# A change to a kernel

A Trainium2 kernel in Tile for eight cores. Each change is traced through the code before it is run; then its result is given, and at the end why.

## The inputs

From the reference program:

~~~python
D_MODEL = 1024
BATCH = 1
SEQ = 512
DEPTH = 1
CHUNK = 64
EPS = 1e-6
ATT_HEADS = 16
ATT_KV_HEADS = 2
HEAD_DIM = 64
ATT_GROUP = ATT_HEADS // ATT_KV_HEADS
ATT_WIDTH = ATT_HEADS * HEAD_DIM
KV_WIDTH = ATT_KV_HEADS * HEAD_DIM
WINDOW = 128
WINDOW_CHUNKS = WINDOW // CHUNK
KEY_BLOCK = (WINDOW_CHUNKS + 1) * CHUNK
ROPE_DIM = HEAD_DIM // 4
ROPE_THETA = 500000.0
SG_BLOCK = 128
SG_GROUPS = 8
SG_WIDTH = 1024
SG_GROUP_WIDTH = SG_WIDTH // SG_GROUPS
N_BRANCHES = 2
IN_SIZES = [ATT_WIDTH, KV_WIDTH, KV_WIDTH, ATT_WIDTH,
            SG_WIDTH, SG_WIDTH, SG_WIDTH,
            N_BRANCHES * D_MODEL]
IN_WIDTH = int(sum(IN_SIZES))
IN_SPLITS = [int(s) for s in np.cumsum(IN_SIZES)[:-1]]
N_META = 16
D_MIX = D_MODEL
D_POOL = D_MIX // 4
POOL_WINDOWS = (2, 4, 8, 16)
POOL_GROUPS = len(POOL_WINDOWS)
POOL_GW = D_POOL // POOL_GROUPS
D_CONV = D_MIX // 4
CONV_K = 31
D_RNN = D_MIX - D_POOL - D_CONV
RG_HEADS = 8
RG_HD = D_RNN // RG_HEADS
RG_CONV_K = 4
RG_C = 8.0
def setup_float32(seed=0):
    out = dict(first_inputs(seed))
    for name, value in second_inputs(seed + 1).items():
        if name != "x":
            out[name + "_2"] = value
    return out
def setup_float32(seed=0):
    import zlib
    import numpy as np
    out = dict(_drawn_inputs(seed))
    spreads = {}
    factors = {'b_merge': 23.925,
     'att_sinks': 48.332,
     'sg_ln_g': 8.0,
     'sg_ln_b': 40.453,
     'convb_dw_b_2': 5.869,
     'convb_ln_g_2': 3.67,
     'convb_ln_b_2': 8.0,
     'rg_b_a_2': 62.499,
     'rg_b_x_2': 42.084,
     'sg_b': 3.02}
    for name, (base, spread) in spreads.items():
        noise = np.random.default_rng([zlib.crc32(name.encode()), seed]).standard_normal(out[name].shape)
        drawn = base * np.exp(spread * noise) if base else spread * noise
        out[name] = __import__('jax').numpy.asarray(drawn.astype(out[name].dtype))
    for name, factor in factors.items():
        out[name] = (out[name] * factor).astype(out[name].dtype)
    return out
def setup_inputs():
    return {k: jnp.asarray(v).astype(jnp.bfloat16) for k, v in setup_float32(0).items()}
~~~

## The kernel

This version passes the check below. Parts that the changes do not touch are left out, as marked.

~~~python
import numpy as np
import ml_dtypes
from concourse import mybir, bass
A = mybir.AluOpType
AF = mybir.ActivationFunctionType
AX = mybir.AxisListType
bf = mybir.dt.bfloat16
f32 = mybir.dt.float32
EPS = 1e-6
SH = ("core_a", "core_b", "hbm")
NB = 2
TB = 512 // NB
TT = TB // 128
NM = 16
def input_shard_spec():
    s1 = (None, SH)
    s2 = (None, None, SH)
    return {
        "att_sinks": s1, "sg_w": (None, SH, None, None), "sg_b": (None, SH, None),
        "sg_ln_g": s1, "sg_ln_b": s1, "w_att_out": s2, "w_sg_out": s2, "w_o": s2,
        "final_g": (SH,), "convb_dw_w_2": s2, "convb_dw_b_2": s1, "convb_ln_g_2": s1,
        "convb_ln_b_2": s1, "rg_conv_w_2": s2, "rg_conv_b_2": s1, "rg_b_a_2": s1,
# ... lines 23 to 53 left out
def kernel(tc, ins, outs):
    nc = tc.nc
    bfc_np, eye_np, pc_np = _tables()
    G = [list(range(8))]
# ... lines 58 to 64 left out
    ve, sc, gp, pe = nc.vector, nc.scalar, nc.gpsimd, nc.tensor
    with tc.sbuf_pool(name="sb", bufs=1) as P, tc.sbuf_pool(name="wk", bufs=2) as W, tc.psum_pool(name="psm", bufs=3) as PM, \
            tc.psum_pool(name="pss", bufs=2) as PS, tc.psum_pool(name="pst", bufs=1) as PT, tc.psum_pool(name="psg", bufs=1) as PG, tc.psum_pool(name="psw", bufs=1) as PC:
        TEMPS = ("tza", "tzs", "szs", "gu", "qb", "qt", "qr", "kb", "kt", "kr", "y1", "y2", "sq", "sqt", "a2", "ib", "mu",
                 "aa", "th", "tri", "xc", "bgr", "bt", "bv", "csq", "cg", "c2", "ct", "gg", "tb", "zc", "relu", "jk", "rd",
                 "hid", "xn", "mix", "vn", "x2", "h4", "pay", "out", "ag", "sg", "y")
        SHARE = {"wdn": "hT", "mj": "junk", "pay70": "wq", "pay71": "wkk", "pay72": "wza", "pay73": "wzs", "outp0": "wga", "outp1": "wgs"}
        def T(shape, dt, name):
            if name in SHARE or name in SHARE.values():
                return P.tile(shape, dt, name=name, tag=SHARE.get(name, name))
            base = name.split("_")[0][:-1]
            if base in TEMPS and name[-1].isdigit():
                if base == "pay":
                    base = name[:4]
                    if base not in ("pay7", "pay8", "pay6", "pay3"):
                        return P.tile(shape, dt, name=name)
                return W.tile(shape, dt, name=name, tag="xn" if base == "out" else base)
            return P.tile(shape, dt, name=name)
        def mmps():
            return PM.tile([128, 512], f32, name="mm")
        def msps():
            return PS.tile([128, 512], f32, name="ms")
# ... lines 87 to 149 left out
        for c0 in (0, 64):
# ... lines 151 to 184 left out
        late = dict(wo=wo, wo2=wo2)
        def load_late(gate):
            wup = T([128, 8, 512], bf, "wup")
            wdn = T([128, 4, 1024], bf, "wdn")
            gp.tensor_copy(wup[0:1, 0:8:2, 0:1], gate.unsqueeze(2).to_broadcast([1, 4, 1]))
            gp.tensor_copy(wdn[0:1, :, 0:1], gate.unsqueeze(2).to_broadcast([1, 4, 1]))
            for k in range(0, 8, 2):
                dma(out=wup[:, k:k + 2, :], in_=col("w_up_2")[:, k:k + 2, :])
            for k in range(4):
                dma(out=wdn[:, k, :], in_=col("w_down_2")[:, k, :])
            late["wup"] = wup
            late["wdn"] = wdn
        nhalf = T([128, 16], f32, "nhalf")
        gp.memset(nhalf[:], -0.5)
        def powm(out, in_):
            n = in_.shape[-1]
            gp.tensor_tensor(out, in_, nhalf[0:in_.shape[0], 0:n], A.pow)
# ... lines 202 to 204 left out
        def table(func, gate):
            sc.activation(dmy[0:1, 1:2], gate, func, scale=0.0)
        table(AF.Gelu, dmy[0:1, 0:1])
        zt = T([128, 512], bf, "zt")
# ... lines 209 to 218 left out
        cxh = T([128, 3 + 528], bf, "cxh")
        ve.memset(cxh[:], 0.0)
        hs = T([64, 528], f32, "hs")
        ones32 = T([64, 1], f32, "ones32")
        gp.memset(ones32[:], 1.0)
        def mkcols(src, n, name):
            t = T([128, n], f32, name)
            tp = PT.tile([128, 1024], bf, name="tp")
# ... lines 227 to 229 left out
        K = {}
        def C(i, n=1, lo=0, hi=128):
            return K["cols"][lo:hi, i:i + n]
        def prep_bias():
            colb = mkcols(rowb, 8, "colb")
            bmh = T([128, 2], f32, "bmh")
            ve.tensor_scalar(bmh[:], colb[:, 0:2], 0.5, None, A.mult)
            sinkf = T([128, 2], f32, "sinkf")
            ve.tensor_copy(sinkf[:, 0:1], sink[:])
            ve.tensor_scalar(sinkf[:, 1:2], sink[:], -1.0, None, A.mult)
            K.update(bmh=bmh, sinkf=sinkf, sgg=colb[:, 2:3])
        def dup_k():
            gp.tensor_copy(wkk[:, :, 64:128], wkk[:, :, 0:64])
        def w2_pack(cc, q):
            w2s = T([128, 8, 224], bf, "w2s")
            for o, w, lo in ((0, 64, 768), (64, 64, 1280), (128, 32, 0), (160, 32, 256), (192, 32, 512)):
                gp.tensor_copy(w2s[:, :, o:o + w], w2r[:, lo:lo + 8 * w].rearrange("p (s c) -> p s c", c=w))
            q.a2a(cc, "w2", 0, w2s[:])
            late["wi2"] = q.buf("w2", 0)
# ... lines 249 to 252 left out
        def prep_sg1():
            wT = T([128, 128], bf, "sgwT")
            tp = PT.tile([128, 1024], bf, name="tp")
            pe.transpose(tp[:, 0:128], sgw[:], identb)
            ve.tensor_copy(wT[:], tp[:, 0:128])
            gp.memset(wT[64:128, 0:64], 0.0)
            br = T([1, 128], f32, "brow")
            gp.tensor_copy(br[:], sgr[0:1, :])
            bs = T([1, 128], f32, "bsrow")
            gp.tensor_copy(bs[:], sgbr[:])
            return wT, br, bs
        def prep_sg2(sg1):
            ps = msps()
            pe.matmul(ps[0:1, 0:128], onec[:], sg1[0][:], start=True, stop=True)
            wi = T([1, 128], f32, "wirow")
            ve.tensor_copy(wi[:], ps[0:1, 0:128])
            return wi
        def prep_sg3(sg1, wi):
            wT, br, bs = sg1
            ps2 = msps()
            pe.matmul(ps2[:, 0:128], br[:], wi[:], start=True, stop=False)
            pe.matmul(ps2[:, 0:128], onrow[:], bs[:], start=False, stop=True)
            rc = T([128, 128], f32, "rconst")
            ve.tensor_copy(rc[:], ps2[:, 0:128])
            return wT, rc
        def prep_rg():
            lam = C(36, lo=0, hi=64)
            t = T([64, 6], f32, "rgt")
            ve.tensor_scalar(t[:, 0:1], lam, -1.0, None, A.mult)
            ve.tensor_tensor(t[:, 1:2], lam, t[:, 0:1], A.max)
            sc.activation(t[:, 2:3], t[:, 1:2], AF.Exp, scale=-1.0)
            sc.activation(t[:, 3:4], t[:, 2:3], AF.Ln, bias=1.0)
            return t
        def prep_rg_b(t):
            ve.scalar_tensor_tensor(t[:, 4:5], t[:, 0:1], 0.0, t[:, 3:4], A.max, A.add)
            o = T([64, 2], f32, "rgsp")
            ve.tensor_scalar(o[:, 0:1], t[:, 4:5], -4.0, None, A.mult)
            ve.tensor_scalar(o[:, 1:2], t[:, 4:5], 4.0, None, A.mult)
            return o
        acc = T([128, 4], f32, "acc")
        rst = T([128, 8], f32, "rst")
        junk = T([128, 1024], bf, "junk")
        S = [dict() for _ in range(NB)]
        NCH = TB // 64
        lnst = T([128, 4, 6], f32, "lnst")
        vgs = [T([128, 128], f32, f"vgt{t}") for t in range(4)]
        gu = T([128, 512], bf, "guall")
        def square(t):
            sc.activation(junk[:], xt[t], AF.Square, accum_out=acc[:, t:t + 1])
        def rstd_a(t):
            ve.tensor_scalar(rst[:, t:t + 1], acc[:, t:t + 1], 1.0 / 1024, EPS, A.mult, A.add)
            powm(rst[:, 4 + t:5 + t], rst[:, t:t + 1])
        def rstd_b(t):
            rd = T([128, 128], bf, f"rd{t}")
            K["rd", t] = rd
            ve.tensor_scalar(rd[:], identb, rst[:, 4 + t:5 + t], None, A.mult)
        def transp(t):
            gB = K["gcol"][:].unsqueeze(2).to_broadcast([128, 8, 128])
            for h in range(2):
                ps = mmps()
                for k in range(4):
                    kk_ = h * 4 + k
                    pe.matmul(ps[:, k * 128:(k + 1) * 128], xt[t][:, kk_ * 128:(kk_ + 1) * 128], K["rd", t][:], start=True, stop=True)
                n = 4 if (h == 0 or t < 2) else 0
                if n:
                    ve.tensor_tensor(hT[:, h * 4:h * 4 + n, t * 128:(t + 1) * 128],
                                     ps[:, 0:n * 128].rearrange("p (k n) -> p k n", k=n), gB[:, h * 4:h * 4 + n, :], A.mult)
                for k in range(n, 4):
                    kk_ = h * 4 + k
                    sc.activation(hT[:, kk_, t * 128:(t + 1) * 128], ps[:, k * 128:(k + 1) * 128], AF.Copy,
                                  scale=K["gcol"][:, kk_:kk_ + 1])
        def A_vs(t):
            ps = mmps()
            for k in range(8):
                pe.matmul(ps[:, 0:128], hT[:, k, t * 128:(t + 1) * 128], wvv[:, k, 64:192], start=k == 0, stop=k == 7)
            sc.activation(vgs[t][:], ps[:, 0:128], AF.Gelu)
            ve.bn_stats(lnst[:, t, :], vgs[t][:])
        def A_u(h):
            if h == 0:
                K["pu"] = PC.tile([128, 512], f32, name="pcv")
            sl = slice(h * 256, (h + 1) * 256)
            for k in range(8):
                pe.matmul(K["pu"][:, sl], wu_[:, k, :], hT[:, k, sl], start=k == 0, stop=k == 7)
            if h == 1:
                sc.activation(gu[:], K["pu"][:], AF.Gelu)
        def proj(w):
            ps = mmps()
            for k in range(8):
                pe.matmul(ps[:], w[:, k, :], hT[:, k, :], start=k == 0, stop=k == 7)
            return ps
# ... lines 343 to 353 left out
        def rope_q(ps, b):
            t1, t2 = rope(ps, b, "q")
            for j in range(2):
                pr = slice(64 * j, 64 * j + 64)
                ve.tensor_tensor(qbd[pr, b * NCH:(b + 1) * NCH, 64 * j:64 * j + 64],
                                 t1[pr, :].rearrange("p (c n) -> p c n", n=64),
                                 t2[pr, :].rearrange("p (c n) -> p c n", n=64), A.add)
        def rope_k(ps, b):
            t1, t2 = rope(ps, b, "k")
            ve.tensor_tensor(kk[:, b * TB:(b + 1) * TB], t1[:], t2[:], A.add)
        def A_v():
            ps = mmps()
            for t in range(4):
                for k in range(8):
                    pe.matmul(ps[:, t * 64:(t + 1) * 64], hT[:, k, t * 128:(t + 1) * 128], wvv[:, k, 0:64],
                              start=k == 0, stop=k == 7)
            sc.copy(vpad[:, :, 64:128], ps[:, 0:256].rearrange("p (t c) -> p t c", c=64))
        def gate_za_mm():
            K["pza"] = proj(wza)
# ... lines 373 to 378 left out
        def gate_zs_mm():
            K["pzs"] = proj(wzs)
        def gate_zs_ev():
            ps = K["pzs"]
            tz = T([128, 512], bf, "tzsa")
            sc.activation(tz[:], ps[:], AF.Tanh, scale=0.5)
            szs = T([128, 512], bf, "szsa")
            ve.scalar_tensor_tensor(szs[:], tz[:], 1.0, ps[:], A.add, A.mult)
            K["su"] = T([128, 512], bf, "sua")
            ve.scalar_tensor_tensor(K["su"][:], gu[:], 0.5, szs[:], A.mult, A.mult)
        def gate_mm(nm):
            K["p" + nm] = proj(wga if nm == "tga" else wgs)
        def gate_ev(nm):
            tz = T([128, 512], bf, nm + "a")
            j = 0 if nm == "tga" else 1
            sc.activation(tz[:], K["p" + nm][:], AF.Tanh, scale=0.5, bias=K["bmh"][:, j:j + 1])
            for b in range(NB):
                S[b][nm] = tz[:, b * TB:(b + 1) * TB]
        def warm(src, n):
            w = src.shape[-1]
            if src is zt:
                w = 512
            wt = PC.tile([128, 512], f32, name="pcv")
            for _ in range(n):
                pe.matmul(wt[:, 0:w], src[:, 0:128], src[:, 0:w], start=True, stop=True)
        M = [dict() for _ in range(4)]
        def at_s(m, pool):
            ps = pool.tile([128, 512], f32, name={id(PG): "pg", id(PC): "pcv", id(PM): "mm"}[id(pool)])
            wid = []
            for par in range(2):
                n = 2 * m + par
                lo = max(0, n - 2) * 64
                hi = (n + 1) * 64
                wid.append(hi - lo)
                pe.matmul(ps[:, par * 256:par * 256 + hi - lo], qbd[:, n, :], kk[:, lo:hi], start=True, stop=True)
            M[m].update(ps=ps, wid=wid)
        def at_max(m):
            ps, wid = M[m]["ps"], M[m]["wid"]
            mx = M[m]["mx"] = T([128, 8], f32, f"mx{m}")
            if m > 0:
                ve.tensor_reduce(mx[:, 0:2], ps[:].rearrange("p (a b) -> p a b", a=2)[:, :, 0:192], AX.X, A.max)
            else:
                for par in range(2):
                    ve.tensor_reduce(mx[:, par:par + 1], ps[:, par * 256:par * 256 + wid[par]], AX.X, A.max)
            ve.tensor_scalar(mx[:, 2:4], mx[:, 0:2], -0.125, K["sinkf"][:, 1:2], A.mult, A.min)
        def at_exp(m):
            ps, wid, mx = M[m]["ps"], M[m]["wid"], M[m]["mx"]
            dn = M[m]["dn"] = T([128, 6], f32, f"dn{m}")
            for par in range(2):
                n = 2 * m + par
                c0 = (64 if par else 0) if m > 0 else 128
                sc.activation(pt[:, n, c0:c0 + wid[par]], ps[:, par * 256:par * 256 + wid[par]], AF.Exp,
                              bias=mx[:, 2 + par:3 + par], scale=0.125, accum_out=dn[:, par:par + 1])
            sc.activation(mx[:, 4:6], mx[:, 2:4], AF.Exp, bias=K["sinkf"][:, 0:1])
        def at_norm(m):
            wid, mx, dn = M[m]["wid"], M[m]["mx"], M[m]["dn"]
            ve.tensor_tensor(dn[:, 2:4], dn[:, 0:2], mx[:, 4:6], A.add)
            ve.reciprocal(dn[:, 4:6], dn[:, 2:4])
            for par in range(2):
                n = 2 * m + par
                c0 = (64 if par else 0) if m > 0 else 128
                ve.tensor_scalar(pt[:, n, c0:c0 + wid[par]], pt[:, n, c0:c0 + wid[par]], dn[:, 4 + par:5 + par], None, A.mult)
        def at_tp(m):
            kts = (0, 1) if m > 0 else (1,)
            tp = M[m]["tp"] = PT.tile([128, 1024], bf, name="tp")
            for par in range(2):
                for kt in kts:
                    pe.transpose(tp[:, (par * 2 + kt) * 128:(par * 2 + kt + 1) * 128],
                                 pt[:, 2 * m + par, kt * 128:(kt + 1) * 128], identb)
        def at_ev(m):
            tp = M[m]["tp"]
            pT = M[m]["pT"] = T([128, 512], bf, f"pT{m}")
            if m > 0:
                (sc.copy if m % 2 else ve.tensor_copy)(pT[:], tp[:, 0:512])
            else:
                for par in range(2):
                    o = (par * 2 + 1) * 128
                    ve.tensor_copy(pT[:, o:o + 128], tp[:, o:o + 128])
        def at_o(m):
            b = m // 2
            mi = m % 2
            if mi == 0:
                S[b]["op"] = msps()
            pT = M[m]["pT"]
            kts = (0, 1) if m > 0 else (1,)
            for par in range(2):
                dst = S[b]["op"][:, (mi * 2 + par) * 64:(mi * 2 + par + 1) * 64]
                cnt = 0
                tot = 2 * len(kts)
                for kt in kts:
                    for j in range(2):
                        vs = vpad[:, m - 1 + kt, 64:192] if j == 0 else vpad[:, m - 1 + kt, 0:128]
                        o = (par * 2 + kt) * 128 + j * 64
                        pe.matmul(dst, vs, pT[:, o:o + 64], start=cnt == 0, stop=cnt == tot - 1)
                        cnt += 1
        def at_send(b, cc, q):
            ag = T([128, TB], bf, f"ag{b}")
            ve.scalar_tensor_tensor(ag[:], S[b]["op"][:, 0:TB], 0.5, K["sza"][:, b * TB:(b + 1) * TB], A.mult, A.mult)
            q.send(cc, "ag", b, ag[:])
        def ln_stat(q):
            g = q.buf("ln", 0)
            mv = T([128, 4, 2], f32, "mv")
            for t in range(4):
                ve.bn_aggr(mv[:, t, :], g[:].rearrange("p r (a c) -> p r a c", c=6)[:, :, t, :])
            vr = T([128, 8], f32, "vr")
            ve.tensor_scalar(vr[:, 0:4], mv[:, :, 1], EPS, None, A.add)
            powm(vr[:, 4:8], vr[:, 0:4])
            K.update(mv=mv, vr=vr)
        def ln_vn():
            mv, vr = K["mv"], K["vr"]
            nm = T([128, 4], f32, "vnm")
            ve.scalar_tensor_tensor(nm[:], mv[:, :, 0], -1.0, vr[:, 4:8], A.mult, A.mult)
            for t in range(4):
                vn = K["vn", t] = T([128, 128], bf, f"vnt{t}")
                sc.activation(vn[:], vgs[t][:], AF.Identity, scale=vr[:, 4 + t:5 + t], bias=nm[:, t:t + 1])
        def sg_mm(b, wT):
            z = S[b]["z"] = msps()
            for i in range(TT):
                pe.matmul(z[:, i * 128:(i + 1) * 128], K["vn", b * TT + i][:], wT[:], start=True, stop=True)
        def sg_ev(b, cc, q, rc):
            z = S[b]["z"]
            mix = T([128, TB], bf, f"mix{b}")
            ve.scalar_tensor_tensor(mix[:].rearrange("p (i c) -> p i c", i=TT), z[:, 0:TB].rearrange("p (i c) -> p i c", i=TT),
                                    K["sgg"], rc[:].unsqueeze(1).to_broadcast([128, TT, 128]), A.mult, A.add)
            sg = T([128, TB], bf, f"sg{b}")
            ve.tensor_tensor(sg[:], mix[:], K["su"][:, b * TB:(b + 1) * TB], A.mult)
            q.send(cc, "sg", b, sg[:])
        def C_mm(b, q, nm):
            s = S[b]
            w = wso if nm == "sg" else wao
            ps = s["p" + nm] = mmps()
            g = q.buf(nm, b)
            for r in range(8):
                pe.matmul(ps[:, 0:TB], w[:, r, :], g[:, r, :], start=r == 0, stop=r == 7)
        def C_ev(b, nm, j):
            s = S[b]
            s["y" + nm] = T([128, TB], bf, f"y{j}{b}")
            ve.scalar_tensor_tensor(s["y" + nm][:], s["tgs" if nm == "sg" else "tga"], 1.0, s["p" + nm][:, 0:TB], A.add, A.mult)
        def C_y(b, cc, q):
            s = S[b]
            y = T([128, TB], bf, f"y{b}")
            ve.tensor_tensor(y[:], s["ysg"][:], s["yag"][:], A.add)
            q.send(cc, "y", b, y[:])
        og = T([128, 2], bf, "og")
        gm = T([128, 1], f32, "gm")
        def prep_D():
            ve.memset(og[:, 0:1], 1.0)
            ve.tensor_tensor(og[:, 1:2], C(18), C(18), A.mult)
            ve.tensor_tensor(gm[:], C(18), C(17), A.mult)
            xoT = T([128, 512], f32, "xoT")
            tp = PT.tile([128, 1024], bf, name="tp")
            for t in range(4):
                pe.transpose(tp[:, t * 128:(t + 1) * 128], xo[:, t, :], identb)
            sc.copy(xoT[:], tp[:, 0:512])
            return xoT
        def stageD(b, cc, q, xoT, nw=0):
            wo = late["wo"]
            s = S[b]
            ps = mmps()
            g = q.buf("y", b)
            for r in range(8):
                pe.matmul(ps[:, 0:TB], wo[:, r, :], g[:, r, :], start=r == 0, stop=r == 7)
            x2 = T([128, TB], f32, f"x2{b}")
            ve.scalar_tensor_tensor(x2[:], ps[:, 0:TB], 0.5, xoT[:, b * TB:(b + 1) * TB], A.mult, A.add)
            sq = T([128, TB], bf, f"sq{b}")
            sc.activation(sq[:], x2[:], AF.Square)
            pay = T([128, TB], bf, f"pay3{b}")
            s["x2"] = x2
            ve.tensor_scalar(pay[:], x2[:], gm[:, 0:1], None, A.mult)
            q.send(cc, "x2", b, pay[:])
            if nw:
                warm(zt, nw)
            st = msps()
            for i in range(TT):
                pe.matmul(st[:, 2 * i:2 * i + 2], sq[:, i * 128:(i + 1) * 128], og[:], start=True, stop=True)
            pst = T([128, 2 * TT], f32, f"pst{b}")
            ve.tensor_copy(pst[:], st[:, 0:2 * TT])
            s["pst"] = pst
            q.send(cc, "st2", b, pst[:])
        def prep_cof():
            tp = PT.tile([128, 1024], bf, name="tp")
            pe.transpose(tp[:, 0:16], cof[:], identb[0:16, 0:16])
            cofc = T([128, 16], bf, "cofc")
            for lo in range(0, 128, 32):
                ve.tensor_scalar(cofc[lo:lo + 32, :], tp[lo:lo + 32, 0:16], 0.5 if lo % 64 else 1.0, None, A.mult)
            return cofc
        def prep_E(cofc):
            cw = T([128, 16, 64], bf, "cw")
            ve.tensor_tensor(cw[:], i64.unsqueeze(1).to_broadcast([128, 16, 64]), cofc[:].unsqueeze(2).to_broadcast([128, 16, 64]),
                             A.mult)
            return dict(cw=cw)
        def prep_E2(E):
            dg = E["dg"] = T([128, 4, 128], bf, "dg")
            cr = T([128, 4], bf, "cr")
            ve.tensor_copy(cr[:], C(37, 4))
            ve.tensor_tensor(dg[:].rearrange("p k (h c) -> p k h c", h=2),
                             identb[:, 64:128].unsqueeze(1).unsqueeze(1).to_broadcast([128, 4, 2, 64]),
                             cr[:].unsqueeze(2).unsqueeze(3).to_broadcast([128, 4, 2, 64]), A.mult)
            E["bax"] = T([128, 1], f32, "bax")
            ve.tensor_scalar(E["bax"][:], C(35), 0.5, None, A.mult)
        def prep_meta():
            mj = T([16, 1024], bf, "mj")
# ... lines 581 to 585 left out
        def prep_meta_b(ma):
            tp = PT.tile([128, 1024], bf, name="tp")
# ... lines 588 to 597 left out
        def prep_G():
            wo2 = late["wo2"]
            for kt in range(2):
                ve.tensor_scalar(wof[:, kt, :], wof[:, kt, :], C(44 + kt), None, A.mult)
            tp = PT.tile([128, 1024], bf, name="tp")
            pbT = T([128, 2, 128], bf, "pbT")
            cpT = T([128, 2, 256], bf, "cpT")
            for kt in range(2):
                pe.transpose(tp[:, kt * 128:(kt + 1) * 128], pbd[:, kt, :], identb)
            for ct in range(2):
                for dt in range(2):
                    o = 256 + dt * 256 + ct * 128
                    pe.transpose(tp[:, o:o + 128], cpw[:, ct, dt * 128:(dt + 1) * 128], identb)
            sc.copy(pbT[:].rearrange("p a b -> p (a b)"), tp[:, 0:256])
            sc.copy(cpT[:].rearrange("p a b -> p (a b)"), tp[:, 256:768])
            return pbT, cpT
        def prep_G_b(half, pbT, cpT):
            wo2 = late["wo2"]
            if True:
                ps = msps()
                for rr in range(4):
                    r = half * 4 + rr
                    pe.matmul(ps[0:32, rr * 128:(rr + 1) * 128], pbT[:, r // 4, (r % 4) * 32:(r % 4) * 32 + 32], wof[:, r // 4, :],
                              start=True, stop=True)
                sc.copy(wo2[0:32, half * 4:half * 4 + 4, :], ps[0:32, :].rearrange("p (a b) -> p a b", a=4))
                ps = msps()
                for rr in range(4):
                    r = half * 4 + rr
                    for dt in range(2):
                        pe.matmul(ps[0:32, rr * 128:(rr + 1) * 128], cpT[:, dt, r * 32:r * 32 + 32], wof[:, 2 + dt, :],
                                  start=dt == 0, stop=dt == 1)
                sc.activation(wo2[32:64, half * 4:half * 4 + 4, :], ps[0:32, :].rearrange("p (a b) -> p a b", a=4), AF.Copy,
                              scale=0.5)
        def geo(b):
            m0 = NM if b == 0 else 0
            return m0, TB + m0, (0 if b == 0 else NM + b * TB), NM + b * TB
        def projB(b, q):
            wi2 = late["wi2"]
            s = S[b]
            g = q.full("x2", b)
            m0, N, p0, q0 = geo(b)
            s["psb"] = mmps()
            s["psB"] = s["psb"][:, 0:N]
            for k in range(8):
                pe.matmul(s["psB"][0:96, :], wi2[:, k, 128:224], g[:, k, 0:N], start=k == 0, stop=k == 7)
        def projA(b, q):
            wi2 = late["wi2"]
            s = S[b]
            g = q.full("x2", b)
            m0, N, p0, q0 = geo(b)
            s["psA"] = s["psb"][:, 256:256 + N] if b > 0 else mmps()[:, 0:N]
            for k in range(8):
                pe.matmul(s["psA"], wi2[:, k, 0:128], g[:, k, 0:N], start=k == 0, stop=k == 7)
        def norm_a(b, q):
            s = S[b]
            red = T([128, 2 * TT], f32, f"red{b}")
            ve.tensor_reduce(red[:], q.buf("st2", b).rearrange("p r c -> p c r"), AX.X, A.add)
            s["red"] = red
            rv = red[:].rearrange("p (i c) -> p c i", c=2)
            rb = T([128, 3 * TT], f32, f"rb{b}")
            s["rb"] = rb
            ve.tensor_scalar(rb[:, 0:TT], rv[:, 0, :], EPS / 1024, EPS * EPS, A.mult, A.add)
            ve.scalar_tensor_tensor(rb[:, TT:2 * TT], rv[:, 1, :], 1.0 / 1024, rb[:, 0:TT], A.mult, A.add)
            powm(rb[:, 2 * TT:], rb[:, TT:2 * TT])
        def norm_b(b, E):
            s = S[b]
            m0, N, p0, q0 = geo(b)
            rb = s["rb"]
            pr = msps()
            for i in range(TT):
                pe.matmul(pr[:, i * 128:(i + 1) * 128], rb[:, 2 * TT + i:2 * TT + i + 1].to_broadcast([128, 128]), eye[:],
                          start=True, stop=True)
            s["row"] = E["row0"] if b == 0 else T([128, TB], f32, f"row{b}")
            ve.tensor_copy(s["row"][:, m0:N], pr[:, 0:TB])
        def norm_c(b):
            s = S[b]
            m0, N, p0, q0 = geo(b)
            c0 = 30 + p0
            ve.tensor_tensor(pu[0:96, c0:c0 + N], s["psB"][0:96, :], s["row"][0:96, 0:N], A.mult)
            s["bt"] = T([64, N], bf, f"bt{b}")
            sc.activation(s["bt"][32:64, :], pu[64:96, c0:c0 + N], AF.Tanh, scale=0.5)
        def norm_d(b):
            s = S[b]
            m0, N, p0, q0 = geo(b)
            ve.tensor_tensor(cxh[:, 3 + p0:3 + p0 + N], s["psA"], s["row"][:, 0:N], A.mult)
        def norm_e(b):
            s = S[b]
            m0, N, p0, q0 = geo(b)
            c0 = 30 + p0
            ve.scalar_tensor_tensor(pu[32:64, c0:c0 + N], s["bt"][32:64, :], 1.0, pu[32:64, c0:c0 + N], A.add, A.mult)
            ve.tensor_copy(pu[64:128, c0 - 1:c0 - 1 + N], pu[0:64, c0:c0 + N])
        def rg_conv(b, E, rg):
            s = S[b]
            m0, N, p0, q0 = geo(b)
            pc = msps()
            for k in range(4):
                pe.matmul(pc[:, 0:N], E["dg"][:, k, :], cxh[:, p0 + k:p0 + k + N], start=k == 0, stop=k == 3)
            s["xc"] = T([128, N], bf, f"xc{b}")
            ve.tensor_scalar(s["xc"][:], pc[:, 0:N], C(34), None, A.add)
            cg = cxh[0:64, 3 + q0:3 + q0 + TB]
            c2 = T([64, TB], bf, f"c2{b}")
            gp.tensor_tensor(c2[:], cg, cg, A.mult)
            gp.tensor_scalar(c2[:], c2[:], 0.044715, 1.0, A.mult, A.add)
            gp.tensor_tensor(c2[:], c2[:], cg, A.mult)
            s["c2"] = c2
        def rg_gate(b, E, rg):
            s = S[b]
            m0, N, p0, q0 = geo(b)
            pg = PG.tile([128, 512], f32, name="pg")
            pe.matmul(pg[:, 0:N], wax[:], s["xc"][0:64, :], start=True, stop=True)
            tri = T([128, N], f32, f"tri{b}")
            sc.activation(tri[:], pg[:, 0:N], AF.Tanh, scale=0.5, bias=E["bax"][:, 0:1])
            s["aa"] = T([64, N], f32, f"aa{b}")
            s["th"] = T([64, N], f32, f"th{b}")
            s["ct"] = T([64, TB], bf, f"ct{b}")
            s["tri"] = tri
            sc.activation(s["aa"][:], tri[0:64, :], AF.Exp, scale=rg[:, 0:1], bias=rg[:, 0:1])
            sc.activation(s["th"][:], tri[0:64, :], AF.Tanh, scale=rg[:, 1:2], bias=rg[:, 1:2])
            sc.activation(s["ct"][:], s["c2"][:], AF.Tanh, scale=0.7978845608028654)
        def conv_mm(b, E, lo=0, hi=16):
            s = S[b]
            m0, N, p0, q0 = geo(b)
            if lo == 0:
                s["pcv"] = PC.tile([128, 512], f32, name="pcv")
            pcv = s["pcv"]
            for j in range(lo, hi):
                kp = 128 if j < 15 else 64
                pe.matmul(pcv[0:64, 0:TB], E["cw"][0:kp, j, :], pu[0:kp, q0 + 2 * j:q0 + 2 * j + TB], start=j == 0, stop=j == 15)
        def conv_ev(b):
            s = S[b]
            pcv = s["pcv"]
            s["cv"] = T([64, TB], f32, f"cv{b}")
            s["csq"] = T([64, TB], f32, f"csq{b}")
            sc.activation(s["csq"][cs_, :], pcv[cs_, 0:TB], AF.Square, bias=C(41, lo=32, hi=64))
            ve.tensor_scalar(s["cv"][cs_, :], pcv[cs_, 0:TB], C(41, lo=32, hi=64), None, A.add)
        def conv_st(b, cc, q):
            s = S[b]
            st = PG.tile([128, 512], f32, name="pg")
            for i in range(TT):
                sl = slice(i * 128, (i + 1) * 128)
                pe.matmul(st[:, 2 * i:2 * i + 1], s["cv"][cs_, sl], ones32[cs_, :], start=True, stop=True)
                pe.matmul(st[:, 2 * i + 1:2 * i + 2], s["csq"][cs_, sl], ones32[cs_, :], start=True, stop=True)
            pay5 = T([128, 2 * TT], f32, f"pay5{b}")
            ve.tensor_copy(pay5[:], st[:, 0:2 * TT])
            q.send(cc, "cst", b, pay5[:])
            s["pay4"] = T([128, TB], bf, f"pay4{b}")
        def pool_ev(b):
            s = S[b]
            sc.copy(s["pay4"][0:32, :], s["pcv"][0:32, 0:TB])
        def rg_a(b):
            s = S[b]
            m0, N, p0, q0 = geo(b)
            a2 = s["a2"] = T([64, N], f32, f"a2{b}")
            ve.tensor_tensor(a2[:], s["aa"][:], s["aa"][:], A.mult)
            ve.scalar_tensor_tensor(a2[:], a2[:], 1.0, s["th"][:], A.add, A.mult)
            s["ib"] = T([64, N], f32, f"ib{b}")
            ve.scalar_tensor_tensor(s["ib"][:], s["tri"][64:128, :], 1.0, s["xc"][64:128, :], A.add, A.mult)
        def rg_mu(b):
            s = S[b]
            m0, N, p0, q0 = geo(b)
            s["mu"] = T([64, N], f32, f"mu{b}")
            sc.activation(s["mu"][:], s["a2"][:], AF.Sqrt, scale=0.0625)
        def rg_b(b):
            s = S[b]
            m0, N, p0, q0 = geo(b)
            ve.tensor_tensor(s["ib"][:], s["ib"][:], s["mu"][:], A.mult)
            ve.tensor_tensor_scan(hs[:, p0:p0 + N], s["aa"][:], s["ib"][:], 0.0 if b == 0 else hs[:, p0 - 1:p0], A.mult, A.add)
        def rg_c(b):
            s = S[b]
            m0, N, p0, q0 = geo(b)
            cg = cxh[0:64, 3 + q0:3 + q0 + TB]
            gg = T([64, TB], bf, f"gg{b}")
            ve.scalar_tensor_tensor(gg[:], s["ct"][:], 1.0, cg, A.add, A.mult)
            ve.tensor_tensor(s["pay4"][64:128, :], gg[:], hs[:, q0:q0 + TB], A.mult)
        def resid_a(b):
            s = S[b]
            rv = s["red"][:].rearrange("p (i c) -> p c i", c=2)
            ra = s["ra"] = T([128, 2 * TT], f32, f"ra{b}")
            ve.tensor_scalar(ra[:, 0:TT], rv[:, 0, :], 1.0 / 1024, EPS, A.mult, A.add)
            powm(ra[:, TT:], ra[:, 0:TT])
        def resid_b(b):
            s = S[b]
            ra = s["ra"]
            pr = PT.tile([128, 512], f32, name="prh", tag="tp")
            for i in range(TT):
                pe.matmul(pr[:, i * 128:(i + 1) * 128], ra[:, TT + i:TT + i + 1].to_broadcast([128, 128]), eye[:],
                          start=True, stop=True)
            s["h"] = T([128, TB], f32, f"h{b}")
            ve.scalar_tensor_tensor(s["h"][:], s["x2"][:], C(18), pr[:, 0:TB], A.mult, A.mult)
        lnh = T([64, 2], f32, "lnh")
        cs_ = slice(32, 64)
        def prep_F():
            ve.tensor_scalar(lnh[cs_, :], C(42, 2, 32, 64), 0.5, None, A.mult)
        def ln_a(b, q):
            s = S[b]
            g = q.buf("cst", b)
            red = T([128, 2 * TT], f32, f"cred{b}")
            ve.tensor_reduce(red[:], g[:].rearrange("p r c -> p c r"), AX.X, A.add)
            w = T([128, 4 * TT], f32, f"cwk{b}")
            rv = red[:].rearrange("p (i c) -> p c i", c=2)
            mean, msq, var, rs = (w[:, j * TT:(j + 1) * TT] for j in range(4))
            ve.tensor_scalar(mean, rv[:, 0, :], 1.0 / 256, None, A.mult)
            ve.tensor_tensor(msq, mean, mean, A.mult)
            ve.scalar_tensor_tensor(var, rv[:, 1, :], 1.0 / 256, msq, A.mult, A.subtract)
            ve.tensor_scalar(var, var, 0.0, EPS, A.max, A.add)
            powm(rs, var)
            s["lnw"] = (mean, rs)
        def ln_b(b, j):
            s = S[b]
            cv = s["cv"][cs_, :]
            a = s["lnw"][j]
            pr = msps()
            for i in range(TT):
                pe.matmul(pr[0:64, i * 128:(i + 1) * 128], a[:, i:i + 1].to_broadcast([128, 64]), eye[:], start=True, stop=True)
            ve.tensor_tensor(cv, cv, pr[cs_, 0:TB], A.subtract if j == 0 else A.mult)
        def ln_c(b, cc, q):
            s = S[b]
            cv = s["cv"][cs_, :]
            tb = T([64, TB], f32, f"tb{b}")
            sc.activation(tb[cs_, :], cv, AF.Tanh, scale=lnh[cs_, 0:1], bias=lnh[cs_, 1:2])
            z = T([64, TB], f32, f"zc{b}")
            ve.tensor_scalar(z[cs_, :], cv, C(42, lo=32, hi=64), C(43, lo=32, hi=64), A.mult, A.add)
            ve.scalar_tensor_tensor(s["pay4"][32:64, :], tb[cs_, :], 1.0, z[cs_, :], A.add, A.mult)
            q.send(cc, "mix", b, s["pay4"][:])
        onec2 = T([128, 1], bf, "onec2")
        gp.memset(onec2[:], 1.0)
        def G_a(b, cc, q):
            wo2 = late["wo2"]
            s = S[b]
            ps = mmps()
            g = q.buf("mix", b)
            for r in range(8):
                pe.matmul(ps[:, 0:TB], wo2[:, r, :], g[:, r, :], start=r == 0, stop=r == 7)
            x3 = s["x3"] = T([128, TB], f32, f"x3{b}")
            ve.tensor_tensor(x3[:], s["h"][:], ps[:, 0:TB], A.add)
            pay = s["pay6"] = T([128, TB], bf, f"pay6{b}")
            ve.tensor_scalar(pay[:], x3[:], C(19), None, A.mult)
            q.send(cc, "x3", b, pay[:])
            sq = s["sq3"] = T([128, TB], bf, f"sq3{b}")
            sc.activation(sq[:], x3[:], AF.Square)
        def G_b(b, cc, q):
            s = S[b]
            st = msps()
            for i in range(TT):
                pe.matmul(st[:, i:i + 1], s["sq3"][:, i * 128:(i + 1) * 128], onec2[:], start=True, stop=True)
            pst = T([128, TT], f32, f"pst3{b}")
            ve.tensor_copy(pst[:], st[:, 0:TT])
            q.send(cc, "st3", b, pst[:])
            tp = msps()
            for i in range(TT):
                pe.transpose(tp[:, i * 128:(i + 1) * 128], s["x3"][:, i * 128:(i + 1) * 128], eye[:])
            s["x3t"] = T([128, TB], f32, f"x3t{b}")
            sc.copy(s["x3t"][:], tp[:, 0:TB])
# ... lines 851 to 885 left out
        def I_(t, cc, q):
# ... lines 887 to 897 left out
            ve.tensor_tensor(pay[:, 0:128], h4[:], gfb[:], A.mult)
            q.send(cc, "fin", t, pay[:])
        def J_(t, cc, q):
            g = q.buf("fin", t)
# ... lines 902 to 905 left out
            o = T([128, 8, 128], bf, f"outp{t % 2}")
            ve.tensor_scalar(o[:], g[:, :, 0:128], red[:, 2:3], None, A.mult)
            eng = nc.sync if t % 2 == 0 else nc.scalar
            eng.dma_start(out=outs[0][0, t * 128:(t + 1) * 128, :], in_=o[:].rearrange("p a b -> p (a b)"))
        class X:
# ... lines 911 to 919 left out
            def make(self, name, b, t, lo, w):
                self.bufs[name, b] = (t, lo, w)
                self.idx[name, b] = len(self.idx)
            def buf(self, name, b):
                t, lo, w = self.bufs[name, b]
                return t[:, :, lo:lo + w]
            def full(self, name, b):
                t, lo, w = self.bufs[name, b]
                return t[:, :, 0:lo + w]
            def send(self, cc, name, b, src, **kw):
                dst = acq = self.buf(name, b)
                if name == "fin":
                    dst = dst.bitcast(mybir.dt.uint16)
                    src = src.bitcast(mybir.dt.uint16)
                sem = cc.sems[self.idx[name, b]]
                kw = kw or dict(repeat="R p f -> S p R f")
                inc = cc.remote_dma_broadcast_einops(dst, src, remote_sem=sem, **kw)
                cc.wait_inc(sem, inc, acquire=[acq])
            def a2a(self, cc, name, b, src):
                self.send(cc, name, b, src, rearrange="R p S f -> S p R f")
        q = X()
        q.make("ln", 0, q.store("g_ln", 24, f32), 0, 24)
        q.make("w2", 0, q.store("wi2", 224, bf), 0, 224)
        for b in range(NB):
            g1 = q.store(f"gA{b}", TB, bf)
            g2 = q.store(f"gB{b}", TB, bf)
            g3 = q.store(f"gC{b}", TB, bf)
            pre = NM if b == 0 else 0
            g4 = q.store(f"gD{b}", max(pre + TB, TT * 130), bf)
            q.make("sg", b, g1, 0, TB)
# ... lines 950 to 960 left out
        with tc.collective(replica_groups=G, shared_outs=[t[:] for t in q.tiles], sems=len(q.idx)) as cc:
            with tc.manual_schedule():
                warm(zt, 10)
                for t in range(4):
                    square(t)
                rstd_a(0)
                rstd_b(0)
                K["gcol"] = mkcols(rowa, 8, "gcol")
                rstd_a(1)
                transp(0)
                warm(zt, 2)
                rstd_b(1)
                rstd_a(2)
                transp(1)
                A_vs(0)
                rstd_b(2)
                rstd_a(3)
                transp(2)
                rstd_b(3)
                A_vs(1)
                transp(3)
                dup_k()
                psq = proj(wq)
                rope_q(psq, 0)
                rope_q(psq, 1)
                psk = proj(wkk)
                A_vs(2)
                rope_k(psk, 0)
                rope_k(psk, 1)
                A_vs(3)
                q.send(cc, "ln", 0, lnst[:].rearrange("p a b -> p (a b)"))
                prep_bias()
                A_u(0)
                A_u(1)
                table(AF.Exp, gu[0:1, 0:1])
                at_s(0, PG)
                at_max(0)
                A_v()
                sg1 = prep_sg1()
                at_s(1, PM)
                at_max(1)
                at_exp(0)
                gate_za_mm()
                at_exp(1)
                sg2 = prep_sg2(sg1)
                ln_stat(q)
                at_norm(0)
                at_s(2, PG)
                at_max(2)
                at_tp(0)
                at_ev(0)
                at_norm(1)
                at_s(3, PC)
                at_max(3)
                at_exp(2)
                gate_za_ev()
                gate_zs_mm()
                at_exp(3)
                at_o(0)
                at_tp(1)
                at_ev(1)
                at_norm(2)
                ln_vn()
                sgp = prep_sg3(sg1, sg2)
                gate_mm("tgs")
                at_o(1)
                at_send(0, cc, q)
                at_tp(2)
                at_ev(2)
                gate_zs_ev()
                sg_mm(0, sgp[0])
                sg_ev(0, cc, q, sgp[1])
                w2_pack(cc, q)
                at_norm(3)
                at_o(2)
                at_tp(3)
                at_ev(3)
                sg_mm(1, sgp[0])
                sg_ev(1, cc, q, sgp[1])
                at_o(3)
                at_send(1, cc, q)
                gate_mm("tga")
                gate_ev("tgs")
                gate_ev("tga")
                K["cols"] = mkcols(rows, 48, "cols")
                cofc = prep_cof()
                E = prep_E(cofc)
                ma = prep_meta()
                C_mm(0, q, "sg")
                C_ev(0, "sg", 1)
                C_mm(0, q, "ag")
                C_ev(0, "ag", 2)
                C_y(0, cc, q)
                xoT = prep_D()
                prep_E2(E)
                rgt = prep_rg()
                prep_F()
                C_mm(1, q, "sg")
                C_ev(1, "sg", 1)
                C_mm(1, q, "ag")
                C_ev(1, "ag", 2)
                C_y(1, cc, q)
                E["row0"] = prep_meta_b(ma)
                rg = prep_rg_b(rgt)
                table(AF.Exp, rg[0:1, 0:1])
                warm(zt, 1)
                stageD(0, cc, q, xoT, 3)
                pg = prep_G()
                stageD(1, cc, q, xoT, 3)
                load_late(S[1]["pst"][0:1, 0:4])
                projB(0, q)
                norm_a(0, q)
                norm_b(0, E)
                projA(0, q)
                norm_c(0)
                norm_d(0)
                projB(1, q)
                norm_e(0)
                rg_conv(0, E, rg)
                norm_a(1, q)
                rg_gate(0, E, rg)
                resid_a(0)
                prep_G_b(0, *pg)
                conv_mm(0, E)
                norm_b(1, E)
                conv_ev(0)
                projA(1, q)
                rg_a(0)
                conv_st(0, cc, q)
                pool_ev(0)
                rg_mu(0)
                table(AF.Exp, S[0]["mu"][0:1, 0:1])
                norm_c(1)
                norm_d(1)
                resid_b(0)
                ln_a(0, q)
                resid_a(1)
                norm_e(1)
                warm(zt, 2)
                rg_conv(1, E, rg)
                ln_b(0, 0)
                rg_gate(1, E, rg)
                rg_b(0)
                conv_mm(1, E, 0, 8)
                ln_b(0, 1)
                rg_c(0)
                conv_mm(1, E, 8, 16)
                ln_c(0, cc, q)
                conv_ev(1)
                conv_st(1, cc, q)
                pool_ev(1)
                rg_a(1)
                rg_mu(1)
                prep_G_b(1, *pg)
                table(AF.Exp, S[1]["mu"][0:1, 0:1])
                resid_b(1)
                warm(zt, 3)
                ln_a(1, q)
                G_a(0, cc, q)
                rg_b(1)
                ln_b(1, 0)
                ln_b(1, 1)
                G_b(0, cc, q)
                rg_c(1)
                ln_c(1, cc, q)
                warm(zt, 2)
                H_up(0, q, (0, 1))
                G_a(1, cc, q)
                H_up(0, q, (2,))
                G_b(1, cc, q)
                H_up(0, q, (3,))
                H_red(0, q)
                H_dn(0, 0, cc, q)
                H_dn(0, 1, cc, q)
                H_up(1, q, (0, 1, 2))
                I_(0, cc, q)
                H_up(1, q, (3,))
                I_(1, cc, q)
                H_red(1, q)
                H_dn(1, 0, cc, q)
                J_(0, cc, q)
                H_dn(1, 1, cc, q)
                J_(1, cc, q)
                I_(2, cc, q)
# ... lines 1145 to 1148 left out
~~~

## The check

Each version is built for the chip and then run in the instruction-level simulator with its race detector on. The run must end, and the outputs must be finite and agree with the reference within bounds. A version can fail by a data race, a semaphore race, a deadlock, NaN or inf, wrong values, a read of memory that it has not written, or a refusal by the build. The simulator fills memory that was never written with NaN and refuses most reads of bytes that still belong to an earlier tile. Tile gives a tile its slot at its first write; tiles of one tag take their slots in the order in which the code first writes them, while other ready work may be reordered; a deadlock over slots is found when the kernel is built.

## Change 1, to the kernel above

~~~diff
--- before.py
+++ after.py
@@ -313,7 +313,7 @@
                 for k in range(4):
                     kk_ = h * 4 + k
                     pe.matmul(ps[:, k * 128:(k + 1) * 128], xt[t][:, kk_ * 128:(kk_ + 1) * 128], K["rd", t][:], start=True, stop=True)
-                n = 4 if (h == 0 or t < 2) else 0
+                n = 4 if (h == 0 or t < 2) else (2 if t == 3 else 0)
                 if n:
                     ve.tensor_tensor(hT[:, h * 4:h * 4 + n, t * 128:(t + 1) * 128],
                                      ps[:, 0:n * 128].rearrange("p (k n) -> p k n", k=n), gB[:, h * 4:h * 4 + n, :], A.mult)
@@ -531,7 +531,7 @@
                 pe.transpose(tp[:, t * 128:(t + 1) * 128], xo[:, t, :], identb)
             sc.copy(xoT[:], tp[:, 0:512])
             return xoT
-        def stageD(b, cc, q, xoT, nw=0):
+        def D_a(b, cc, q, xoT):
             wo = late["wo"]
             s = S[b]
             ps = mmps()
@@ -546,8 +546,10 @@
             s["x2"] = x2
             ve.tensor_scalar(pay[:], x2[:], gm[:, 0:1], None, A.mult)
             q.send(cc, "x2", b, pay[:])
-            if nw:
-                warm(zt, nw)
+            s["sq2"] = sq
+        def D_b(b, cc, q):
+            s = S[b]
+            sq = s["sq2"]
             st = msps()
             for i in range(TT):
                 pe.matmul(st[:, 2 * i:2 * i + 2], sq[:, i * 128:(i + 1) * 128], og[:], start=True, stop=True)
@@ -674,6 +676,10 @@
             m0, N, p0, q0 = geo(b)
             c0 = 30 + p0
             ve.tensor_tensor(pu[0:96, c0:c0 + N], s["psB"][0:96, :], s["row"][0:96, 0:N], A.mult)
+        def norm_bt(b):
+            s = S[b]
+            m0, N, p0, q0 = geo(b)
+            c0 = 30 + p0
             s["bt"] = T([64, N], bf, f"bt{b}")
             sc.activation(s["bt"][32:64, :], pu[64:96, c0:c0 + N], AF.Tanh, scale=0.5)
         def norm_d(b):
@@ -752,6 +758,13 @@
             ve.scalar_tensor_tensor(a2[:], a2[:], 1.0, s["th"][:], A.add, A.mult)
             s["ib"] = T([64, N], f32, f"ib{b}")
             ve.scalar_tensor_tensor(s["ib"][:], s["tri"][64:128, :], 1.0, s["xc"][64:128, :], A.add, A.mult)
+        def rg_gg(b):
+            s = S[b]
+            m0, N, p0, q0 = geo(b)
+            cg = cxh[0:64, 3 + q0:3 + q0 + TB]
+            gg = s["gg"] = T([64, TB], bf, f"gg{b}")
+            gp.tensor_scalar(gg[:], s["ct"][:], 1.0, None, A.add)
+            gp.tensor_tensor(gg[:], gg[:], cg, A.mult)
         def rg_mu(b):
             s = S[b]
             m0, N, p0, q0 = geo(b)
@@ -766,9 +779,7 @@
             s = S[b]
             m0, N, p0, q0 = geo(b)
             cg = cxh[0:64, 3 + q0:3 + q0 + TB]
-            gg = T([64, TB], bf, f"gg{b}")
-            ve.scalar_tensor_tensor(gg[:], s["ct"][:], 1.0, cg, A.add, A.mult)
-            ve.tensor_tensor(s["pay4"][64:128, :], gg[:], hs[:, q0:q0 + TB], A.mult)
+            ve.tensor_tensor(s["pay4"][64:128, :], s["gg"][:], hs[:, q0:q0 + TB], A.mult)
         def resid_a(b):
             s = S[b]
             rv = s["red"][:].rearrange("p (i c) -> p c i", c=2)
@@ -977,39 +988,40 @@
                 rstd_a(3)
                 transp(2)
                 rstd_b(3)
+                transp(3)
                 A_vs(1)
-                transp(3)
                 dup_k()
                 psq = proj(wq)
+                A_u(0)
                 rope_q(psq, 0)
                 rope_q(psq, 1)
                 psk = proj(wkk)
                 A_vs(2)
+                A_vs(3)
+                q.send(cc, "ln", 0, lnst[:].rearrange("p a b -> p (a b)"))
                 rope_k(psk, 0)
                 rope_k(psk, 1)
-                A_vs(3)
-                q.send(cc, "ln", 0, lnst[:].rearrange("p a b -> p (a b)"))
-                prep_bias()
-                A_u(0)
+                w2_pack(cc, q)
                 A_u(1)
                 table(AF.Exp, gu[0:1, 0:1])
                 at_s(0, PG)
+                prep_bias()
                 at_max(0)
                 A_v()
-                sg1 = prep_sg1()
                 at_s(1, PM)
                 at_max(1)
+                sg1 = prep_sg1()
                 at_exp(0)
                 gate_za_mm()
                 at_exp(1)
                 sg2 = prep_sg2(sg1)
-                ln_stat(q)
                 at_norm(0)
                 at_s(2, PG)
                 at_max(2)
                 at_tp(0)
                 at_ev(0)
                 at_norm(1)
+                ln_stat(q)
                 at_s(3, PC)
                 at_max(3)
                 at_exp(2)
@@ -1020,18 +1032,17 @@
                 at_tp(1)
                 at_ev(1)
                 at_norm(2)
+                sgp = prep_sg3(sg1, sg2)
+                gate_zs_ev()
                 ln_vn()
-                sgp = prep_sg3(sg1, sg2)
-                gate_mm("tgs")
                 at_o(1)
                 at_send(0, cc, q)
                 at_tp(2)
                 at_ev(2)
-                gate_zs_ev()
+                at_norm(3)
+                gate_mm("tgs")
                 sg_mm(0, sgp[0])
                 sg_ev(0, cc, q, sgp[1])
-                w2_pack(cc, q)
-                at_norm(3)
                 at_o(2)
                 at_tp(3)
                 at_ev(3)
@@ -1053,26 +1064,30 @@
                 C_y(0, cc, q)
                 xoT = prep_D()
                 prep_E2(E)
-                rgt = prep_rg()
+                pg = prep_G()
                 prep_F()
                 C_mm(1, q, "sg")
                 C_ev(1, "sg", 1)
                 C_mm(1, q, "ag")
                 C_ev(1, "ag", 2)
                 C_y(1, cc, q)
+                rgt = prep_rg()
+                prep_G_b(0, *pg)
                 E["row0"] = prep_meta_b(ma)
                 rg = prep_rg_b(rgt)
                 table(AF.Exp, rg[0:1, 0:1])
-                warm(zt, 1)
-                stageD(0, cc, q, xoT, 3)
-                pg = prep_G()
-                stageD(1, cc, q, xoT, 3)
-                load_late(S[1]["pst"][0:1, 0:4])
+                D_a(0, cc, q, xoT)
+                prep_G_b(1, *pg)
+                D_b(0, cc, q)
+                D_a(1, cc, q, xoT)
                 projB(0, q)
                 norm_a(0, q)
+                D_b(1, cc, q)
                 norm_b(0, E)
+                load_late(S[1]["pst"][0:1, 0:4])
                 projA(0, q)
                 norm_c(0)
+                norm_bt(0)
                 norm_d(0)
                 projB(1, q)
                 norm_e(0)
@@ -1080,49 +1095,49 @@
                 norm_a(1, q)
                 rg_gate(0, E, rg)
                 resid_a(0)
-                prep_G_b(0, *pg)
                 conv_mm(0, E)
                 norm_b(1, E)
                 conv_ev(0)
                 projA(1, q)
-                rg_a(0)
+                norm_c(1)
                 conv_st(0, cc, q)
                 pool_ev(0)
+                norm_bt(1)
+                rg_a(0)
                 rg_mu(0)
                 table(AF.Exp, S[0]["mu"][0:1, 0:1])
-                norm_c(1)
                 norm_d(1)
+                norm_e(1)
+                rg_gg(0)
+                rg_conv(1, E, rg)
+                ln_a(0, q)
                 resid_b(0)
-                ln_a(0, q)
                 resid_a(1)
-                norm_e(1)
-                warm(zt, 2)
-                rg_conv(1, E, rg)
+                rg_gate(1, E, rg)
+                conv_mm(1, E, 0, 8)
                 ln_b(0, 0)
-                rg_gate(1, E, rg)
                 rg_b(0)
-                conv_mm(1, E, 0, 8)
                 ln_b(0, 1)
+                conv_mm(1, E, 8, 16)
                 rg_c(0)
-                conv_mm(1, E, 8, 16)
                 ln_c(0, cc, q)
                 conv_ev(1)
                 conv_st(1, cc, q)
                 pool_ev(1)
                 rg_a(1)
                 rg_mu(1)
-                prep_G_b(1, *pg)
+                rg_gg(1)
                 table(AF.Exp, S[1]["mu"][0:1, 0:1])
                 resid_b(1)
-                warm(zt, 3)
+                warm(zt, 5)
                 ln_a(1, q)
+                rg_b(1)
                 G_a(0, cc, q)
-                rg_b(1)
                 ln_b(1, 0)
                 ln_b(1, 1)
-                G_b(0, cc, q)
                 rg_c(1)
                 ln_c(1, cc, q)
+                G_b(0, cc, q)
                 warm(zt, 2)
                 H_up(0, q, (0, 1))
                 G_a(1, cc, q)
~~~

### Trace

1. The diff, in order.
- `transp`: `n` becomes 2 for `t == 3`, `h == 1`; touches `hT[:, 4:8, 384:512]` and one "mm" bank.
- `stageD` becomes `D_a` and `D_b`, joined by `s["sq2"]`; the `warm` inside goes.
- `norm_c` loses its tanh to `norm_bt`, which writes `s["bt"]`.
- `rg_gg` is new on `gp` and writes tag "gg"; `rg_c` reads `s["gg"]`.
- First schedule part: `transp(3)`, `A_u(0)`, `A_vs(3)`, the "ln" send, `w2_pack`, `prep_bias`, `prep_sg1`, `ln_stat`, `prep_sg3`, `gate_zs_ev`, `gate_mm("tgs")` and `at_norm(3)` move.
- Second part: `prep_G`, `prep_G_b`, `prep_rg`, the D halves and `load_late` move.
- Third part: `rg_a(0)`, `norm_c(1)`, `norm_e(1)`, `rg_conv(1)`, `ln_a(0)`, `rg_gate(1)`, `conv_mm(1, ...)`, `rg_b` and `G_b(0)`, among others, move; a `warm(zt, 2)` goes and `warm(zt, 3)` becomes `warm(zt, 5)`.

2. `transp`. For t=3, h=0, n=4 as before. For h=1, n=2: `ve` writes `hT[:, 4:6, 384:512]` from `ps[:, 0:256]` viewed as (2, 128), with `gB[:, 4:6, :]`; all three shapes are [128, 2, 128]. `for k in range(n, 4)` gives k=2, 3, which write `hT[:, 6]` and `hT[:, 7]` with `gcol` columns 6 and 7. All eight k are covered once. VectorE and ScalarE now read one PSUM bank in the same call; the Trainium skill (PSUM page) says two engines on one bank and quadrant at once collide. Is that ordered? The t=0 and t=1 calls do not mix engines in one bank, so this is new. Tile serializes accesses of two engines to one bank of a tensor, and this `ps` is one Tile tensor. That closes it.

3. "mm" slots (three) early on. `psq` takes one, `psk` the second, `A_vs(2)` the third, and `A_vs(3)` needs `psq` gone. Its readers are in `rope_q(psq, 0)` and `rope_q(psq, 1)`, both written before `psk`. `psk` is held over `A_vs(2)` and `A_vs(3)`; those two are emptied by their Gelu, which precede `rope_k`. Later `A_v`, `at_s(1, PM)` and `gate_za_mm` find slots whose readers are all earlier.

4. "pcv" (one slot). `A_u(0)` now opens `K["pu"]` before `rope_q`, and it stays open until the Gelu in `A_u(1)`. Does anything between take "pcv"? The calls are `rope_q`, `proj`, `A_vs`, `q.send`, `rope_k`, `w2_pack`. `proj` and `A_vs` use `mmps()`. The body of `rope` is left out, so whether it takes a PSUM tile, and of which pool, cannot be seen; no printed line puts it on "pcv". `at_s(3, PC)` comes after the Gelu. In `A_u(1)`, `start=True` on columns 256:512 clears bits in the whole bank, but the first half's group has stopped and its data stays.

5. Attention names. `prep_bias()` now follows `at_s(0, PG)`, which reads only `qbd` and `kk`; `at_max(0)`, the first reader of `K["sinkf"]`, still follows it. `prep_sg1` precedes `prep_sg2(sg1)`. `ln_stat` precedes `ln_vn`, which reads `K["mv"]` and `K["vr"]`. `lnst` has all four rows before its send, because `A_vs(3)` precedes it. `gate_zs_ev` reads `K["pzs"]` and `gu`, both made earlier, and sets `K["su"]` before `sg_ev(0)`. `at_norm(3)` follows `at_exp(3)` and precedes `at_tp(3)`.

6. "ms" (two slots) here: `prep_sg2` is emptied by `wi`; `S[0]["op"]` is held from `at_o(0)` to `at_send(0)`; `prep_sg3` takes the other and is emptied by `rc`. Then `z` of batch 0, `S[1]["op"]` and `z` of batch 1, never more than two. "tp" (one slot) is emptied inside each prep or by the `at_ev` after its `at_tp`. `gate_mm("tgs")` holds one "mm" until `gate_ev("tgs")`, with "tga" the second.

7. `w2_pack` earlier. It copies `w2r` on `gp` and sends into its own store `wi2`. The load of `w2r` is unseen, but it is created ahead of the schedule, so it cannot depend on something issued later. Its send has its own `cc.sems` index. Every core sends "ln" then "w2" alike, each wait following its own send, so no circle forms between cores.

8. The D halves. `s["sq2"] = sq` is set in `D_a(b)`, read in `D_b(b)`. `sq0` and `sq1` use the two slots of "sq"; `sq30` has base "sq3", outside `TEMPS`, so it does not compete. Sequence: `D_a(0)`, `prep_G_b(1)`, `D_b(0)`, `D_a(1)`, `projB(0)`, `norm_a(0)`, `D_b(1)`. `norm_a(0)` waits on "st2" of batch 0, which every core sends in the earlier `D_b(0)`. The pst copy of `D_b(1)` on VectorE sits behind `norm_a(0)`, and nothing in `norm_a(0)` needs batch 1. `load_late` reads `S[1]["pst"]` after `D_b(1)`; [0:1, 0:4] fits 2·TT = 4 columns. `wdn` takes the `hT` slot, last read in `gate_mm("tga")`.

9. `prep_G` earlier. It needs `C(44 + kt)`, so `K["cols"]`, set before `C_mm(0, q, "sg")`. `wof`, `pbd`, `cpw` come from unseen loads; `late` holds `wo2` from the start. Its "tp" is evacuated by two `sc.copy` before `prep_meta_b`. `prep_G_b(0)` and `(1)` each use two "ms" tiles, each read by ScalarE at once. All of `wo2` rows 0:64 are written long before `G_a(0)`. `prep_rg` still precedes `prep_rg_b`.

10. `pu` in the third part. For b=0, `norm_e(0)` writes rows 64:128, columns 29:301. For b=1, c0 = 302: `norm_c(1)` writes rows 0:96, columns 302:558; `norm_bt(1)` reads rows 64:96 there; `norm_e(1)` then overwrites rows 64:128, columns 301:557. Could `norm_c(1)` spoil `conv_mm(0)`? That reads 16+2j to 272+2j: j=0 16:272, j=7 30:286, j=15 46:302 on 64 rows. Disjoint. `conv_mm(1)` at j=14 reads 300:556; on rows 64:128 column 300 is from `norm_e(0)`, the rest from `norm_e(1)`, which is issued first. `norm_c(1)` follows `norm_b(1)` and `projB(1)`; `projA(1)` in columns 256:512 of that bank clears bits, not the finished data.

11. `rg_gg`. Operands `ct`, `gg`, `cxh` are all SBUF, rows 0:64, legal for `gp`. `ct` is written in `rg_gate(b)`, before `rg_gg(b)` for both b. For b=0 `cg` is columns 19:275, while `norm_d(1)` writes 275:531. Does rounding 1+ct to bf16 matter? At ct in [-1, -0.5] the sum is exact on that grid; above, it costs about 2^-8 relative, comparable to the rounding of the bf16 product itself. `s["gg"]` exists before `rg_c(b)`. On the Pool cores, the Trainium skill's GPSIMD page warns of cross-core reads; here each core reads the partitions that it wrote itself.

12. Remaining slots. "pg": `rg_gate(0)`, `conv_st(0)`, `rg_gate(1)`, `conv_st(1)`, each emptied before the next. "pcv": batch 0 is read by `conv_ev(0)` and `pool_ev(0)` before `conv_mm(1, E, 0, 8)`; `warm(zt, 5)` follows `pool_ev(1)`, and the removed warms had no readers. `resid_b(0)` empties its "tp". `norm_d(1)` precedes `rg_conv(1)`. `rg_b(0)` precedes `rg_b(1)`. `pay4` of batch 1 has all its row ranges before `ln_c(1)`. `G_b(0)` follows `G_a(0)`, whose `sq3` and `x3` it reads; its later send changes nothing in what "mix" of batch 1 needs. Some buffer assignments in `q.make` are left out and cannot be traced.

13. Weighing. No printed line fails. The riskiest new access is `K["pu"]` held open over `rope_q` and `rope_k`; it closes with the Gelu `sc.activation(gu[:], K["pu"][:], AF.Gelu)` provided the unseen `rope` stays off "pcv". The second risk, early `norm_c(1)` on `pu`, closes by the disjoint columns 302 and up. The forecast is a pass, with some doubt for a slot deadlock in unseen code.

Verdict before the run: it passes the check (chance of passing: 83 in 100).

### Result

The version passed the check.

## Why change 1 passed

A near version was refused by the build:

~~~text
ValueError: I-1101: Engine Pool is invalid for TensorScalarPtr instruction. Must be DVE. A scalar_tensor_tensor runs only on the Vector engine (DVE), and the compiler refuses the program. Use nc.vector.scalar_tensor_tensor
~~~

From that version to this one:

~~~diff
--- before.py
+++ after.py
@@ -758,5 +758,5 @@
             ve.scalar_tensor_tensor(a2[:], a2[:], 1.0, s["th"][:], A.add, A.mult)
             s["ib"] = T([64, N], f32, f"ib{b}")
-            gp.scalar_tensor_tensor(s["ib"][:], s["tri"][64:128, :], 1.0, s["xc"][64:128, :], A.add, A.mult)
+            ve.scalar_tensor_tensor(s["ib"][:], s["tri"][64:128, :], 1.0, s["xc"][64:128, :], A.add, A.mult)
         def rg_gg(b):
             s = S[b]
@@ -764,5 +764,6 @@
             cg = cxh[0:64, 3 + q0:3 + q0 + TB]
             gg = s["gg"] = T([64, TB], bf, f"gg{b}")
-            gp.scalar_tensor_tensor(gg[:], s["ct"][:], 1.0, cg, A.add, A.mult)
+            gp.tensor_scalar(gg[:], s["ct"][:], 1.0, None, A.add)
+            gp.tensor_tensor(gg[:], gg[:], cg, A.mult)
         def rg_mu(b):
             s = S[b]
~~~

The most fragile place is the new `rg_gg`, which moves the gate product from VectorE to Pool. `rg_c` had computed it as one fused `ve.scalar_tensor_tensor`.

The lines that keep it legal are `gp.tensor_scalar(gg[:], s["ct"][:], 1.0, None, A.add)` and `gp.tensor_tensor(gg[:], gg[:], cg, A.mult)`: two Pool instructions that together give (ct + 1)·cg, with the sum kept in `gg` between them. Both kinds already run on Pool for `c2` in `rg_conv`.

The near version wrote `gp.scalar_tensor_tensor` for `gg` and also for `s["ib"]` in `rg_a`. Its build stopped with "Engine Pool is invalid for TensorScalarPtr instruction. Must be DVE". The message names neither line. Either fits, since each alone is that instruction on Pool. Here `gg` is split in two and `ib` is on `ve`, as in the kernel before the change.

The deciding rule, that a scalar_tensor_tensor runs only on the Vector engine, comes from the message.

The data is in order too: `rg_gate(b)` writes `ct` before `rg_gg(b)`, and `rg_c(b)` reads `s["gg"]` later. For b=0 `cg` is columns 19:275 of `cxh`, while `norm_d(1)` writes 275:531.

On a chip. No chip run of this version is shown, and a pass in the simulator leaves that open.

The trace in hindsight. The forecast was right. Step 11 comes nearest: it checks the operands, the columns and the order of `rg_gg`. Its "legal for `gp`" rests on memory and rows, though, and never asks whether the instruction kind is allowed on Pool, which is what the near version broke. Step 13 then ranks `K["pu"]` and the early `norm_c(1)` as the riskiest places and leaves `rg_gg` out.

Step 12 is false in "has all its row ranges before `ln_c(1)`": by then `pool_ev(1)` has written rows 0:32 and `rg_c(1)` rows 64:128, and `ln_c(1)` itself writes 32:64 before its send.

Steps 4, 7, 9 and 12 lean in part on left-out lines (`rope`, the loads, some `q.make` calls). The pass settles the slot-deadlock doubt for this build.

To carry over. When elementwise work moves from VectorE to Pool, check the instruction kind as well as the operands: a fused scalar_tensor_tensor is refused there, while a tensor_scalar with `A.add` followed by a tensor_tensor with `A.mult` builds, as this version shows.
